# Weight-ring release in the decoder step: split-weight slots freed by the matmuls' own semaphores instead of a separate counter

A Trainium2 kernel in raw Bass, reviewed for correctness before it was run.

## The reference

~~~python
import jax, jax.numpy as jnp
from jax import lax
import numpy as np
D_MODEL = 1024
BATCH = 1
SEQ = 512
DEPTH = 2
DEC_BATCH = 8
DEC_SEQ = 8
PAST_LEN = 2048
PAGE_SIZE = 128
N_A = DEPTH // 2
N_B = DEPTH - N_A
CONV_WIDTH = 31
D_FF = 4 * D_MODEL
PLE_DIM = 256
N_HEADS = 8
QK_NOPE = 128
QK_ROPE = 64
V_HEAD = 128
KV_LORA = 512
Q_LORA = 768
ROPE_THETA = 10000.0
Q_BLOCK = 128
EPS = 1e-6
SM_SCALE = (QK_NOPE + QK_ROPE) ** -0.5
kernel_name = 'yoco_conformer_mla_decoder_step'
def rms_norm(x, g):
    xf = x.astype(jnp.float32)
    y = xf * lax.rsqrt(jnp.mean(xf * xf, axis=-1, keepdims=True) + EPS)
    return (y * g.astype(jnp.float32)).astype(x.dtype)
def layer_norm(x, g, b):
    xf = x.astype(jnp.float32)
    mu = jnp.mean(xf, axis=-1, keepdims=True)
    var = jnp.mean(jnp.square(xf - mu), axis=-1, keepdims=True)
    y = (xf - mu) * lax.rsqrt(var + EPS)
    return (y * g.astype(jnp.float32) + b.astype(jnp.float32)).astype(x.dtype)
def rope(x, pos):
    half = x.shape[-1] // 2
    freqs = 1.0 / (ROPE_THETA ** (jnp.arange(half, dtype=jnp.float32) / half))
    ang = pos.astype(jnp.float32)[:, None] * freqs[None, :]
    ang = ang.reshape(ang.shape[:1] + (1,) * (x.ndim - 3) + ang.shape[1:])
    cos, sin = jnp.cos(ang), jnp.sin(ang)
    xf = x.astype(jnp.float32)
    x1, x2 = xf[..., :half], xf[..., half:]
    return jnp.concatenate([x1 * cos - x2 * sin, x1 * sin + x2 * cos], axis=-1).astype(x.dtype)
def conformer_conv(h, conv_prev, w_pw1, w_dw, b_dw, ln_g, ln_b, w_pw2):
    a, gate = jnp.split(h @ w_pw1, 2, axis=-1)
    v = a * jax.nn.sigmoid(gate)
    full = jnp.concatenate([conv_prev.astype(v.dtype), v], axis=1)
    y = lax.conv_general_dilated(full, w_dw[:, None, :], window_strides=(1,), padding='VALID',
                                 dimension_numbers=('NWC', 'WIO', 'NWC'),
                                 feature_group_count=D_MODEL) + b_dw
    y = jax.nn.silu(layer_norm(y, ln_g, ln_b))
    return y @ w_pw2, full[:, -(CONV_WIDTH - 1):]
def sq_relu_mlp(h, w_up, w_down):
    return jnp.square(jax.nn.relu(h @ w_up)) @ w_down
def shared_kv(x, pos, kv_in_g, w_dkv, kv_norm_g):
    h = rms_norm(x, kv_in_g)
    ckr = h @ w_dkv
    c_kv = rms_norm(ckr[..., :KV_LORA], kv_norm_g)
    k_rope = rope(ckr[..., KV_LORA:], pos)
    return c_kv, k_rope
def mla_query(h, pos, w_dq, q_norm_g, w_uq, w_uk):
    B, T = h.shape[:2]
    cq = rms_norm(h @ w_dq, q_norm_g)
    q = (cq @ w_uq).reshape(B, T, N_HEADS, QK_NOPE + QK_ROPE)
    q_rope = rope(q[..., QK_NOPE:], pos)
    q_lat = jnp.einsum('bthn,chn->bthc', q[..., :QK_NOPE], w_uk)
    return q_lat, q_rope
def latent_scores(q_lat, q_rope, c, kr):
    s = jnp.einsum('bqhc,bkc->bhqk', q_lat, c, preferred_element_type=jnp.float32)
    s = s + jnp.einsum('bqhr,bkr->bhqk', q_rope, kr, preferred_element_type=jnp.float32)
    return s * SM_SCALE
def prompt_attention(q_lat, q_rope, c, kr, pos):
    B, T = q_lat.shape[:2]
    nb = T // Q_BLOCK
    def block(args):
        ql, qr, qp = args
        s = latent_scores(ql, qr, c, kr)
        s = jnp.where(pos[None, :] <= qp[:, None], s, -jnp.inf)
        p = jax.nn.softmax(s, axis=-1).astype(c.dtype)
        return jnp.einsum('bhqk,bkc->bqhc', p, c)
    ql = q_lat.reshape(B, nb, Q_BLOCK, N_HEADS, KV_LORA).swapaxes(0, 1)
    qr = q_rope.reshape(B, nb, Q_BLOCK, N_HEADS, QK_ROPE).swapaxes(0, 1)
    qp = pos.reshape(nb, Q_BLOCK)
    o = lax.map(block, (ql, qr, qp))
    return o.swapaxes(0, 1).reshape(B, T, N_HEADS, KV_LORA)
def sample_attention(q_lat, q_rope, past_c, past_kr, c, kr):
    T = q_lat.shape[1]
    P = past_c.shape[1]
    s_past = latent_scores(q_lat, q_rope, past_c, past_kr)
    s_new = latent_scores(q_lat, q_rope, c, kr)
    s_new = jnp.where(jnp.tril(jnp.ones((T, T), dtype=bool)), s_new, -jnp.inf)
    p = jax.nn.softmax(jnp.concatenate([s_past, s_new], axis=-1), axis=-1).astype(c.dtype)
    return (jnp.einsum('bhqk,bkc->bqhc', p[..., :P], past_c)
            + jnp.einsum('bhqk,bkc->bqhc', p[..., P:], c))
def mla_output(o_lat, w_uv, w_o):
    B, T = o_lat.shape[:2]
    o = jnp.einsum('bthc,chv->bthv', o_lat, w_uv).reshape(B, T, N_HEADS * V_HEAD)
    return o @ w_o
def run_group(x, ple, pos, conv_prev, past_c, past_kr, W):
    new_conv = []
    c_kv = None
    k_rope = None
    for i in range(DEPTH):
        h = rms_norm(x, W['norm_mix_pre'][i])
        if i < N_A:
            m, st = conformer_conv(h, conv_prev[i], W['conv_pw1'][i], W['conv_dw'][i], W['conv_dw_bias'][i],
                                   W['conv_ln_g'][i], W['conv_ln_b'][i], W['conv_pw2'][i])
            new_conv.append(st)
        else:
            j = i - N_A
            if j == 0:
                c_kv, k_rope = shared_kv(x, pos, W['kv_in_norm'], W['w_dkv'], W['kv_norm'])
            q_lat, q_rope = mla_query(h, pos, W['w_dq'][j], W['q_norm'][j], W['w_uq'][j], W['w_uk'])
            if past_c is None:
                o_lat = prompt_attention(q_lat, q_rope, c_kv, k_rope, pos)
            else:
                o_lat = sample_attention(q_lat, q_rope, past_c, past_kr, c_kv, k_rope)
            m = mla_output(o_lat, W['w_uv'], W['w_o'][j])
        x = x + rms_norm(m, W['norm_mix_post'][i])
        h = rms_norm(x, W['norm_ff_pre'][i])
        x = x + rms_norm(sq_relu_mlp(h, W['w_up'][i], W['w_down'][i]), W['norm_ff_post'][i])
        x = x + jax.nn.sigmoid(x @ W['ple_gate'][i]) * (ple[i] @ W['ple_proj'][i])
    return x, jnp.stack(new_conv), c_kv, k_rope
def setup_inputs(seed: int = 0) -> dict:
    key = jax.random.key(seed)
    ks = iter(jax.random.split(key, 48))
    def nrm(shape, scale):
        return jax.random.normal(next(ks), shape, jnp.float32) * scale
    def gain(shape):
        return 1.0 + nrm(shape, 0.05)
    n_pages = PAST_LEN // PAGE_SIZE
    n_used = DEC_BATCH * n_pages
    n_phys = n_used + n_used // 4
    page_table = jax.random.permutation(next(ks), n_phys)[:n_used].reshape(DEC_BATCH, n_pages).astype(jnp.int32)
    return {
        'x_prompt': nrm((BATCH, SEQ, D_MODEL), 1.0),
        'x_sample': nrm((DEC_BATCH, DEC_SEQ, D_MODEL), 1.0),
        'state_conv': nrm((N_A, DEC_BATCH, CONV_WIDTH - 1, D_MODEL), 1.0),
        'cache_kv_latent': nrm((n_phys, PAGE_SIZE, KV_LORA), 1.0),
        'cache_k_rope': nrm((n_phys, PAGE_SIZE, QK_ROPE), 1.0),
        'page_table': page_table,
        'p_prompt': nrm((DEPTH, BATCH, SEQ, PLE_DIM), 1.0),
        'p_sample': nrm((DEPTH, DEC_BATCH, DEC_SEQ, PLE_DIM), 1.0),
        'norm_mix_pre': gain((DEPTH, D_MODEL)),
        'norm_mix_post': gain((DEPTH, D_MODEL)),
        'norm_ff_pre': gain((DEPTH, D_MODEL)),
        'norm_ff_post': gain((DEPTH, D_MODEL)),
        'conv_pw1': nrm((N_A, D_MODEL, 2 * D_MODEL), D_MODEL ** -0.5),
        'conv_dw': nrm((N_A, CONV_WIDTH, D_MODEL), CONV_WIDTH ** -0.5),
        'conv_dw_bias': nrm((N_A, D_MODEL), 0.01),
        'conv_ln_g': gain((N_A, D_MODEL)),
        'conv_ln_b': nrm((N_A, D_MODEL), 0.01),
        'conv_pw2': nrm((N_A, D_MODEL, D_MODEL), D_MODEL ** -0.5),
        'kv_in_norm': gain((D_MODEL,)),
        'w_dkv': nrm((D_MODEL, KV_LORA + QK_ROPE), D_MODEL ** -0.5),
        'kv_norm': gain((KV_LORA,)),
        'w_uk': nrm((KV_LORA, N_HEADS, QK_NOPE), KV_LORA ** -0.5),
        'w_uv': nrm((KV_LORA, N_HEADS, V_HEAD), KV_LORA ** -0.5),
        'w_dq': nrm((N_B, D_MODEL, Q_LORA), D_MODEL ** -0.5),
        'q_norm': gain((N_B, Q_LORA)),
        'w_uq': nrm((N_B, Q_LORA, N_HEADS * (QK_NOPE + QK_ROPE)), Q_LORA ** -0.5),
        'w_o': nrm((N_B, N_HEADS * V_HEAD, D_MODEL), (N_HEADS * V_HEAD) ** -0.5),
        'w_up': nrm((DEPTH, D_MODEL, D_FF), D_MODEL ** -0.5),
        'w_down': nrm((DEPTH, D_FF, D_MODEL), D_FF ** -0.5),
        'ple_proj': nrm((DEPTH, PLE_DIM, D_MODEL), PLE_DIM ** -0.5),
        'ple_gate': nrm((DEPTH, D_MODEL, D_MODEL), D_MODEL ** -0.5),
    }
def reference(x_prompt, x_sample, state_conv, cache_kv_latent, cache_k_rope, page_table, p_prompt, p_sample,
              norm_mix_pre, norm_mix_post, norm_ff_pre, norm_ff_post,
              conv_pw1, conv_dw, conv_dw_bias, conv_ln_g, conv_ln_b, conv_pw2,
              kv_in_norm, w_dkv, kv_norm, w_uk, w_uv,
              w_dq, q_norm, w_uq, w_o,
              w_up, w_down, ple_proj, ple_gate):
    W = {
        'norm_mix_pre': norm_mix_pre, 'norm_mix_post': norm_mix_post,
        'norm_ff_pre': norm_ff_pre, 'norm_ff_post': norm_ff_post,
        'conv_pw1': conv_pw1, 'conv_dw': conv_dw, 'conv_dw_bias': conv_dw_bias,
        'conv_ln_g': conv_ln_g, 'conv_ln_b': conv_ln_b, 'conv_pw2': conv_pw2,
        'kv_in_norm': kv_in_norm, 'w_dkv': w_dkv, 'kv_norm': kv_norm, 'w_uk': w_uk, 'w_uv': w_uv,
        'w_dq': w_dq, 'q_norm': q_norm, 'w_uq': w_uq, 'w_o': w_o,
        'w_up': w_up, 'w_down': w_down, 'ple_proj': ple_proj, 'ple_gate': ple_gate,
    }
    B, T = x_prompt.shape[:2]
    conv0 = jnp.zeros((N_A, B, CONV_WIDTH - 1, D_MODEL), x_prompt.dtype)
    y_prompt, conv_p, c_p, kr_p = run_group(x_prompt, p_prompt, jnp.arange(T), conv0, None, None, W)
    DB, TS = x_sample.shape[:2]
    past_len = page_table.shape[1] * PAGE_SIZE
    past_c = cache_kv_latent[page_table].reshape(DB, past_len, KV_LORA)
    past_kr = cache_k_rope[page_table].reshape(DB, past_len, QK_ROPE)
    y_sample, conv_s, c_s, kr_s = run_group(x_sample, p_sample, past_len + jnp.arange(TS), state_conv,
                                            past_c, past_kr, W)
    return (y_prompt, y_sample, conv_p, conv_s, c_p, kr_p, c_s, kr_s)
_drawn_inputs = setup_inputs
def setup_inputs(seed=0):
    import zlib
    import numpy as np
    out = dict(_drawn_inputs(seed))
    spreads = {}
    factors = {'conv_dw_bias': 2.947, 'conv_ln_b': 6.042}
    for name, (base, spread) in spreads.items():
        noise = np.random.default_rng([zlib.crc32(name.encode()), seed]).standard_normal(out[name].shape)
        drawn = base * np.exp(spread * noise) if base else spread * noise
        out[name] = __import__('jax').numpy.asarray(drawn.astype(out[name].dtype))
    for name, factor in factors.items():
        out[name] = (out[name] * factor).astype(out[name].dtype)
    return out
~~~

## The kernel before

This version passed the check below.

Parts that the change does not touch are left out, as marked.

~~~python
from contextlib import ExitStack
import numpy as np
import concourse.bass as bass
from concourse import mybir
F32 = mybir.dt.float32
F32R = mybir.dt.float32r
I32 = mybir.dt.int32
ACT = mybir.ActivationFunctionType
ALU = mybir.AluOpType
AX = mybir.AxisListType
P = 128
D = 1024
KT = D // P
TP, TS = 512, 64
T = TP + TS
H = T // 2
NS, TQ = 8, 8
CW = 31
FF = 4 * D
FC = 4
NCH = FF // P // FC
PLE = 256
NH, DN, DR, DV = 8, 128, 64, 128
CL, QL = 512, 768
PAGES, PAGE = 16, 128
EPS = 1e-6
SCALE = (DN + DR) ** -0.5
NEG = -1e30
RING, WRING = 4, 2
SLOT = 4 * (CL + DR)
WSLOT = 2048
VP = TP + CW - 1
VSQ = TQ + CW - 1
VW = VP + NS * VSQ
# ... lines 35 to 39 left out
PHASES = [("pw1", 8, KT, 2, 2), ("pw2", 4, KT, 2, 1), ("mlp0", 4 * NCH, 0, 0, 1), ("ple0", 1, 2, 8, 1),
# ... lines 41 to 44 left out
PARTS, KIND = [], []
# ... lines 46 to 53 left out
LANDED = [16 * sum(PARTS[g % RING:g + 1:RING]) for g in range(len(PARTS))]
STATS = [("x0", KT), ("lm", KT), ("lv", KT), ("y0", KT), ("x1", KT), ("m0", KT), ("x2", KT), ("ck", CL // P),
         ("cq", QL // P), ("y1", KT), ("x3", KT), ("m1", KT)]
NT = dict(STATS)
BLOCKS = [("x0", 0), ("x0", 1), ("lm", 0), ("lm", 1), ("lv", 0), ("lv", 1), ("y0", 0), ("x1", 0), ("y0", 1), ("x1", 1),
          ("m0", 0), ("m0", 1), ("x2", 0), ("x2", 1), ("ck", 0), ("ck", 1), ("cq", 0), ("cq", 1),
          ("y1", 0), ("x3", 0), ("y1", 1), ("x3", 1), ("m1", 0), ("m1", 1)]
SUMS = [("x0", 0), ("x0", 1), ("lm", 0), ("lm", 1), ("lv", 0), ("lv", 1), ("y0", 0), ("y0", 1), ("x1", 0), ("x1", 1),
        ("m0", 0), ("m0", 1), ("x2", 0), ("x2", 1), ("ck", 0), ("ck", 1), ("cq", 0), ("cq", 1),
        ("y1", 0), ("y1", 1), ("x3", 0), ("x3", 1), ("m1", 0), ("m1", 1)]
SQ = Order([(s, h, m) for s, h in BLOCKS if s != "lm" for m in range(NT[s])])
ACC = Order([(s, h, m) for s, h in BLOCKS for m in range(NT[s])])
SUM = Order(SUMS)
ROOT = Order([(s, h) for s, h in SUMS if s != "lm"])
SCALED_BY_INPUT = ("m0", "m1", "ck", "cq")
ROW = Order([(s, h) for s, h in SUMS if s in SCALED_BY_INPUT])
RSTD = SUM
SPLITS = [("x0", KT), ("sw", KT), ("ff0", KT), ("g0", KT), ("kv", KT), ("mx", KT), ("cq", QL // P), ("o", NH),
          ("ff1", KT), ("g1", KT)]
A = Order([(v, h, m) for v, n in SPLITS for h in range(2) for m in range(n)])
XS = ["y0", "m0", "y1", "m1"]
XU = Order([(s, h, m) for s in XS for h in range(2) for m in range(KT)])
GATE_ORDER = [(h, 2 * s + t) for s in range(4) for h in range(2) for t in range(2)]
XG = Order([(g, h, m) for g in range(2) for h, m in GATE_ORDER])
SC = Order([(s, h, m) for s in ("sw", "y0", "m0", "ck", "cq", "y1", "m1")
            for h in range(2) for m in range(NT.get(s, KT))])
GAINS = [("mix_pre0", KT), ("mix_pre1", KT), ("mix_post0", KT), ("mix_post1", KT), ("ff_pre0", KT), ("ff_pre1", KT),
# ... lines 81 to 86 left out
NG = _c
EVACUATED = {"y0": "pw2", "y1": "wo", "m0": "mlp0", "m1": "mlp1", "ck": "dkv", "cq": "dq"}
BANKS = 4
UP = 8
CHUNK = 24
# ... lines 92 to 98 left out
def decoder_step(nc, io):
    with ExitStack() as ctx:
        def sb(name, shape, dt=F32):
            return ctx.enter_context(nc.sbuf_tensor(name, shape, dt))
        def sem(name):
            return ctx.enter_context(nc.semaphore(name))
        bank = [ctx.enter_context(nc.psum_tensor(f"bank{i}", [P, 512], F32)) for i in range(8)]
        X = sb("X", [P, KT, T])
        AH, AL = sb("AH", [P, KT, T], F32R), sb("AL", [P, KT, T], F32R)
        BH, BL = sb("BH", [P, FC, T], F32R), sb("BL", [P, FC, T], F32R)
        Y = sb("Y", [P, KT, T])
        RAW = sb("RAW", [P, RING, SLOT])
        WH, WL = sb("WH", [P, WRING, WSLOT], F32R), sb("WL", [P, WRING, WSLOT], F32R)
# ... lines 112 to 120 left out
        S = sb("S", [P, 8064])
        V = S[:, 0:KT * VW].rearrange("p (m c) -> p m c", m=KT)
# ... lines 123 to 129 left out
        QR = S[:, 0:2304].rearrange("p (j t) -> p j t", j=4)
        KR = S[:, 2304:2880]
        QLAT = S[:, 2880:4928].rearrange("p (c q) -> p c q", c=4)
        CS = S[:, 4928:5184].rearrange("p (c t) -> p c t", c=4)
        QRS = S[:, 5184:5696]
        CK = S[:, 5696:8000].rearrange("p (c t) -> p c t", c=4)
        PT = S[:, 5696:7744].rearrange("p (k q) -> p k q", k=4)
        SPT = S[:, 5696:5952].rearrange("p (k q) -> p k q", k=4)
        OUT, OUTN = S[0:64, 5952:6464], S[0:64, 6464:6976]
        COS, SIN, ROT = S[:, 2880:3456], S[:, 3456:4032], S[:, 4032:4160]
        kv_stage = S[:, 4160:4736]
        kT = sq[:, :, :].rearrange("p a b -> p (a b)")[:, 0:TP]
        vn = root[:, :, :].rearrange("p a b -> p (a b)")[:, 0:TP]
        ukT = acc[:, :, :].rearrange("p a b -> p (a b)")[:, 0:TP]
        PB = [prod[:, :, :].rearrange("p a b -> p (a b)")[:, 0:TP],
              scaled[:, :, :].rearrange("p a b -> p (a b)")[:, 0:TP]]
        flat = {n: t[:, :, :].rearrange("p a b -> p (a b)") for n, t in
                (("prod", prod), ("scaled", scaled), ("sq", sq), ("root", root), ("acc", acc))}
        cmask = R2[:, :, :].rearrange("p a b -> p (a b)")[:, 0:P]
        nmask = R2[:, :, :].rearrange("p a b -> p (a b)")[0:64, P:P + TQ]
        landed = [sem(f"landed{i}") for i in range(RING)]
        hi_done, lo_done, w_used, pe_read_raw = sem("hi_done"), sem("lo_done"), sem("w_used"), sem("pe_read_raw")
        unit_done, bank_free = sem("unit_done"), sem("bank_free")
        consts, ones_set, vecs, x_in, x_stage_in = sem("consts"), sem("ones_set"), sem("vecs"), sem("x_in"), sem("x_stage_in")
        turned, unturned = sem("turned"), sem("unturned")
        sq_done, acc_done, sum_done, root_done, rstd_done = (sem("sq_done"), sem("acc_done"), sem("sum_done"),
                                                             sem("root_done"), sem("rstd_done"))
        row_step = sem("row_step")
        a_hi, a_lo, x_done, sc_done = sem("a_hi"), sem("a_lo"), sem("x_done"), sem("sc_done")
        xg_done, y_out = sem("xg_done"), [sem("y_out0"), sem("y_out1")]
        out_sem = sem("out_sem")
        SG = NS // 2 * (CW - 1)
# ... lines 162 to 190 left out
        SLABS = {n: s for n, s, *_ in PHASES}
        KR_STEP = 7
        STATES = [(m, g) for m in range(KT) for g in range(2)] + [(None, 0), (None, 1)]
        NORM_OF = {"sw": "lv"}
        SM = Order([("mask",), ("new_top",)] + [(w, j) for j in range(4) for w in ("top", "bias", "sum")])
        NSM = len(SM.at)
        OUTS = 6
# ... lines 198 to 222 left out
        def cache_loads(sp):
            g0 = RAW0["cache"]
            with sp.Fori(0, NS) as i:
# ... lines 226 to 228 left out
                for j in range(RING):
                    pages = [sp.value_load(table[0:1, 4 * j + q:4 * j + q + 1], min_val=0,
                                           max_val=io["cache_kv_latent"].shape[0] - 1) for q in range(4)]
                    sp.wait_ge(pe_read_raw, 1 + j + RING * i)
                    sp.wait_ge(ones_set, 1)
                    if j == 0:
                        sp.wait_ge(lo_done, DENSE0["kvh"] + 4)
                    for q in range(4):
                        dst = RAW[:, (g0 + j) % RING].rearrange("p (a c) -> p a c", a=1)
# ... lines 238 to 245 left out
        def _(sp):
            def put(g, parts, dst_slot, i=None, per=0):
                for dst, src in parts:
                    sp.dma_start(dst, src).then_inc(landed[g % RING], 16)
# ... lines 250 to 253 left out
            def free(g, i=0):
                kind, j = KIND[g - RING]
                if kind == "cache":
                    sp.wait_ge(pe_read_raw, 4 + j + 1)
                    return
                if kind == "kvh":
                    sp.wait_ge(pe_read_raw, j + 1)
                sp.wait_ge(lo_done, DENSE0[kind] + j + 1)
            def dense(phase, w, kt, n):
                for j in range(SLABS[phase]):
# ... lines 264 to 268 left out
            def mlp(layer, phase):
# ... lines 270 to 272 left out
                with sp.Fori(0, NCH) as i:
                    for j in range(RING):
                        g = g0 + j
                        dst = slot(g, 0, WSLOT)
                        sp.wait_ge(lo_done, d0 + j - RING + 1 + RING * i)
                        sp.wait_ge(ones_set, 1)
                        if j < 2:
# ... lines 280 to 310 left out
            def pw1_slab(g, m):
                for a in range(2):
                    sp.dma_start(slot(g, 0, WSLOT).rearrange("p (m k a n) -> p m k a n", m=1, k=KT, a=2)[:, :, :, a],
                                 pw1[:, m, a]).then_inc(landed[g % RING], 16)
            for j in range(2):
                pw1_slab(j, slice(j, j + 1))
# ... lines 317 to 381 left out
        NK, NKR = scratch[:, 0:32].rearrange("p (c t) -> p c t", c=4), scratch[0:DR, 32:40]
        SN, PN = scratch[0:64, 64:72], scratch[0:64, 72:80]
        TOP, NM, ALPHA, PSUMS, SUMQ = (scratch[0:64, 80 + 8 * k:88 + 8 * k] for k in range(5))
        QS = flat["prod"][:, 0:256].rearrange("p (c q) -> p c q", c=4)
        QSR = flat["prod"][:, 256:384].rearrange("p (r q) -> p r q", r=2)
        NEWC, NPT = flat["sq"][0:TQ, 0:CL], flat["root"][0:TQ, 0:64]
        SP = flat["scaled"][0:64, 0:512]
        rope_bank = bank[3][:, 0:256].rearrange("p (a b) -> p a b", a=4)
        DUP = flat["sq"][:, 0:256].rearrange("p (e c) -> p e c", e=2)
# ... lines 391 to 396 left out
            return 1024 if (k, j) == ("dkv", 2) else floats.get(k, 2048)
        def landed_at(d):
            g = dense_slabs[d][0]
            return landed[g % RING], LANDED[g]
        def raw_of(d):
            return RAW[:, dense_slabs[d][0] % RING, 0:slab_size(d)]
        def prev(order, key, back):
            n = order.at[key] - back
            return next((k for k, v in order.at.items() if v == n), None)
        @block.scalar
        def _(act):
            def hi(d, i=None, per=16):
                s, v = landed_at(d)
                if i is None:
                    act.wait_ge(s, v)
                    act.wait_ge(w_used, d + 1)
                else:
                    act.wait_ge(s, v + per * i)
                    act.wait_ge(w_used, d + 1 + RING * i)
                nc.scalar.activation(WH[:, d % WRING, 0:slab_size(d)], raw_of(d), ACT.Copy).then_inc(hi_done, 1)
            def square(st, h, m, src):
                before = prev(SQ, (st, h, m), 2)
                if before:
                    act.wait_ge(acc_done, ACC(*before))
                nc.scalar.activation(sq[:, SQ(st, h, m) % 2, :], src, ACT.Square).then_inc(sq_done, 1)
            def root_of(st, h):
                if st in SCALED_BY_INPUT:
                    act.wait_ge(row_step, ROW(st, h))
# ... lines 425 to 433 left out
            def split(v, h, m, src):
                if v in read_before:
                    act.wait_ge(unit_done, unit_end(read_before[v], h))
                if v in ("g0", "g1"):
                    act.wait_ge(unit_done, UNIT0["mlp" + v[1]] + CHUNK * NCH)
                g = gain_of[v]
                if g:
# ... lines 441 to 465 left out
            with act.Fori(0, 2) as i:
                for j in range(4):
                    hi(j + 1, i, 32 if j < 3 else 16)
                    for h in range(2):
                        act.wait_ge(bank_free, freed(4 * j + 2 * h + 1) + 16 * i)
                        nc.scalar.activation(prod[:, h, :], prod[:, h, :], ACT.Sigmoid).then_inc(gate_sig, 1)
            for e, (m, g) in enumerate(STATES):
# ... lines 473 to 502 left out
            def after_mixer(st, v, stx):
                for h in range(2):
                    for m in range(KT):
                        act.wait_ge(bank_free, freed(unit_of(st, h, m)))
                        square(st, h, m, half(Y, m, h))
                    root_of(st, h)
# ... lines 509 to 512 left out
            def mlp(layer):
# ... lines 514 to 516 left out
                with act.Fori(0, NCH) as i:
                    for j in range(4):
# ... lines 519 to 521 left out
                        for k in range(5):
                            n = 4 * j + k
                            if k < 4:
                                act.wait_ge(unit_done, u0 + n + 1 + CHUNK * i)
                                nc.scalar.activation(scaled[:, n % 2, :], bank[(u0 + n) % BANKS][:, 0:H], ACT.Relu)\
                                    .then_inc(relu_done, 1)
                            if k:
                                n, q = n - 1, k - 1
                                act.wait_ge(bank_free, freed(u0 + n) + CHUNK * i)
                                nc.scalar.activation(half(BH, 2 * j + q % 2, q // 2), prod[:, n % 2, :], ACT.Copy)\
                                    .then_inc(u_hi, 1)
# ... lines 533 to 540 left out
                for h in range(2):
                    for m in range(KT):
                        act.wait_ge(bank_free, freed(unit_of(st, h, m)))
                        square(st, h, m, half(Y, m, h))
                    root_of(st, h)
# ... lines 546 to 551 left out
                for j in range(4):
                    if d0 + j + 1 < len(dense_slabs):
                        hi(d0 + j + 1)
                    for k in range(4):
                        n = 4 * j + k
                        act.wait_ge(unit_done, u0 + n + 1)
                        if n >= 2:
                            act.wait_ge(bank_free, freed(u0 + n - 2))
                        nc.scalar.activation(prod[:, n % 2, :], bank[(u0 + n) % BANKS][:, 0:H], ACT.Sigmoid)\
                            .then_inc(sig_done, 1)
# ... lines 562 to 576 left out
            for h in range(2):
                for m in range(4):
                    act.wait_ge(bank_free, freed(unit_of("ck", h, m)))
                    square("ck", h, m, half(CK, m, h))
                root_of("ck", h)
# ... lines 582 to 585 left out
            for h in range(2):
                for m in range(6):
                    act.wait_ge(bank_free, freed(unit_of("cq", h, m)))
                    square("cq", h, m, half(Y, m, h))
                root_of("cq", h)
# ... lines 591 to 609 left out
            for hd in range(NH):
# ... lines 611 to 644 left out
                if hd == 0:
                    act.wait_ge(unit_done, unit_end("uq", 1))
                nc.scalar.activation(AH[:, hd, 0:TP], bank[7][:, 0:TP], ACT.Copy).then_inc(a_hi, 1)
            def key(c, n):
                act.wait_ge(page_mm, c + 1 + 5 * n)
                if c == 0:
                    act.wait_ge(score_mm, n + 1)
                dst, src = (BH[:, c, 0:TP], bank[4 + c][:, 0:TP]) if c < 4 else (BH[:, :, TP:T], rope_bank)
                nc.scalar.activation(dst, src, ACT.Copy).then_inc(key_hi, 1)
            def queries(i):
                act.wait_ge(new_in, 5 + 5 * i)
                act.wait_ge(score_mm, 1 + 4 * i)
                nc.scalar.activation(AH[:, 0:4, TP:T], QS, ACT.Copy).then_inc(q_hi, 1)
                nc.scalar.activation(AH[:, 4:6, TP:T], QSR, ACT.Copy).then_inc(q_hi, 1)
            def new_values(i):
                act.wait_ge(new_nat, 2 + i)
                nc.scalar.activation(NEWC, bank[4][0:TQ, 0:CL], ACT.Copy).then_inc(new_nat_c, 1)
            def slab(j, i, last):
# ... lines 663 to 674 left out
                act.wait_ge(spt_mm, j + 1 + 4 * i)
                act.wait_ge(pe_read_raw, 4 + j + 4 * i)
                nc.scalar.activation(SPT, bank[1][:, 0:256].rearrange("p (k q) -> p k q", k=4), ACT.Copy)\
                    .then_inc(spt_c, 1)
# ... lines 679 to 696 left out
            for hd in range(NH):
                if hd % 4 == 0:
                    hi(DENSE0["uv"] + hd // 4 + 1)
                act.wait_ge(uv_mm, hd + 1)
                nc.scalar.activation(AH[:, hd, TP:T], bank[hd % 4][:, 0:TS], ACT.Copy).then_inc(a_hi, 1)
            hi_steps("wo")
# ... lines 703 to 720 left out
        def _(pool):
            def lo(d, i=None):
                pool.wait_ge(hi_done, d + 1 + (0 if i is None else RING * i))
                n = slab_size(d)
                nc.gpsimd.tensor_tensor(WL[:, d % WRING, 0:n], raw_of(d), WH[:, d % WRING, 0:n].bitcast(F32),
                                        ALU.subtract).then_inc(lo_done, 1)
            def add(st, h, m, src, own=True):
                if st == "lm":
# ... lines 729 to 742 left out
                    pool.wait_ge(rstd_done, RSTD(NORM_OF.get(st, st), h))
                before = prev(SC, (st, h, m), 2)
                if before:
                    s, v = scaled_read(before)
                    pool.wait_ge(s, v)
                nc.gpsimd.tensor_tensor(scaled[:, SC(st, h, m) % 2, :], src, R2[:, h, :], ALU.mult).then_inc(sc_done, 1)
            nc.gpsimd.memset(ones[:], 1.0).then_inc(ones_set, 1)
            nc.gpsimd.memset(eps[:], EPS).then_inc(ones_set, 1)
            nc.gpsimd.memset(V[:, :, 0:CW - 1], 0.0).then_inc(ones_set, 1)
            for s, n in ((bank_free, BANKS), (w_used, WRING), (v_done, 3), (u_lo, 2), (key_lo, 5), (score_mm, 1), (new_nat, 1),
                         (lat_out, 1)):
                pool.sem_inc(s, n)
            lo(0)
            for h in range(2):
                for m in range(KT):
                    add("x0", h, m, None)
            pool.wait_ge(unturned_v, 13)
            pool.wait_ge(unturned_a, 13)
            with pool.Fori(0, 2) as i:
                for j in range(4):
# ... lines 763 to 765 left out
                    nc.gpsimd.tensor_tensor(vm[:, 0, CW - 1:CW - 1 + H], scaled[:, 0, :], prod[:, 0, :], ALU.mult)\
                        .then_inc(v_done, 1)
                    pool.wait_ge(gate_sig, 2 * j + 2 + 8 * i)
                    nc.gpsimd.tensor_tensor(vm[:, 0, CW - 1 + H:VP], scaled[:, 1, 0:TP - H], prod[:, 1, 0:TP - H],
                                            ALU.mult).then_inc(v_done, 1)
                    nc.gpsimd.tensor_tensor(
                        vm[:, 0, VP:VW].rearrange("p (s c) -> p s c", s=NS)[:, :, CW - 1:VSQ],
                        scaled[:, 1, TP - H:H].rearrange("p (s c) -> p s c", s=NS),
                        prod[:, 1, TP - H:H].rearrange("p (s c) -> p s c", s=NS), ALU.mult).then_inc(v_done, 1)
            for h in range(2):
                for m in range(KT):
# ... lines 777 to 797 left out
            def mlp(layer):
                phase = f"mlp{layer}"
                d0, b0 = DENSE0[phase], UP * NCH * layer
                with pool.Fori(0, NCH) as i:
                    for j in range(4):
                        lo(d0 + j + 1, i)
                        if j < 2:
                            for k in range(4):
                                n, h, m = 4 * j + k, k // 2, 2 * j + k % 2
                                pool.wait_ge(u_hi, b0 + n + 1 + UP * i)
                                nc.gpsimd.tensor_tensor(half(BL, m, h), prod[:, n % 2, :], half(BH, m, h).bitcast(F32),
                                                        ALU.subtract).then_inc(u_lo, 1)
                st = f"m{layer}"
                for h in range(2):
# ... lines 812 to 849 left out
        def _(dve):
# ... lines 851 to 891 left out
            def evacuate(phase, dst, units):
                for n, (h, m) in enumerate(units):
                    u = UNIT0[phase] + n
                    dve.wait_ge(unit_done, u + 1)
                    nc.vector.tensor_copy(dst(h, m), bank[u % BANKS][:, 0:H]).then_inc(bank_free, 1)
            pairs = [(h, 2 * j + t) for j in range(4) for h in range(2) for t in range(2)]
            for e in range(0, 26, 2):
# ... lines 899 to 915 left out
            with dve.Fori(0, 2) as i:
                for j in range(4):
                    for h in range(2):
                        for t, buf in enumerate((scaled, prod)):
                            n = 4 * j + 2 * h + t
                            dve.wait_ge(unit_done, n + 1 + 16 * i)
                            if t == 0:
                                dve.wait_ge(v_done, 3 * j + 1 + 2 * h + 12 * i)
                            nc.vector.tensor_tensor(buf[:, h, :], bank[n % BANKS][:, 0:H], R1[:, h, :], ALU.mult)\
                                .then_inc(bank_free, 1)
# ... lines 926 to 1124 left out
            def gather(i):
                dve.wait_ge(new_nat, i + 1)
                nc.vector.tensor_copy(NK, CS[:, :, bass.ds(TQ * i, TQ)]).then_inc(new_in, 1)
                nc.vector.tensor_copy(NKR, KR[0:DR, bass.ds(TP + TQ * i, TQ)]).then_inc(new_in, 1)
# ... lines 1129 to 1138 left out
            def key(c, n):
                dve.wait_ge(key_hi, c + 1 + 5 * n)
                dst, part, src = (BL[:, c, 0:TP], BH[:, c, 0:TP], bank[4 + c][:, 0:TP]) if c < 4 else \
                    (BL[:, :, TP:T], BH[:, :, TP:T], rope_bank)
                nc.vector.tensor_tensor(dst, src, part.bitcast(F32), ALU.subtract).then_inc(key_lo, 1)
            def step(ins):
                ins.then_inc(sm_step, 1)
# ... lines 1146 to 1154 left out
            def slab(j, i, first, last):
                if j == 3 and not last:
                    gather(i + 1)
                dve.wait_ge(score_mm, j + 2 + 4 * i)
                step(nc.vector.tensor_reduce(col(TOP, j), bank[0][0:64, :], AX.X, ALU.max))
                dve.wait_ge(sm_step, SM("top", j) + NSM * i)
# ... lines 1161 to 1177 left out
            def gain_output(j, i):
                dve.wait_ge(pe_read_raw, 5 + j + 4 * i)
                if j == 0:
                    nc.vector.tensor_copy(OUT, bank[2][0:64, :]).then_inc(out_done, 1)
# ... lines 1182 to 1227 left out
        def _(pe):
# ... lines 1229 to 1238 left out
            def unit(u, d, kt, n, c, h, src, ready=None, i=None, per_iter=0, last_of_slab=False):
                b = bank[u % BANKS][:, 0:H]
                pe.wait_ge(bank_free, u + 1 if i is None else u + 1 + per_iter * i)
                for k in range(kt):
                    if ready:
                        ready(k)
                    ins = three(b, wslab(d, kt, n, k, c), ab(*src, k, h), k == 0, k == kt - 1, None)
                ins.then_inc(unit_done, 1)
            def slab_ready(d, i=None):
                pe.wait_ge(lo_done, d + 1 if i is None else d + 1 + RING * i)
            def slab_used(d):
                pe.wait_ge(unit_done, 0)
            Asrc, Bsrc = (AH, AL), (BH, BL)
            def total(st, h):
# ... lines 1253 to 1258 left out
            def product(phase, kt, n, tiles, v, slabs=None, src=None):
                u = UNIT0[phase]
                for j in range(SLABS[phase]):
# ... lines 1262 to 1265 left out
                    for h in range(2):
                        for t in range(nt):
                            def ready(k, h=h):
                                if v and j == 0 and t == 0:
                                    pe.wait_ge(a_lo, A(v, h, k))
                            b = bank[u % BANKS][:, 0:H]
                            pe.wait_ge(bank_free, u + 1)
                            for k in range(kt):
                                ready(k)
                                ins = three(b, wslab(d, kt, w, k, t * P), ab(*(src or Asrc), k, h), k == 0,
                                            k == kt - 1, None)
                            ins.then_inc(unit_done, 1)
                            u += 1
                    pe.wait_ge(unit_done, u)
                    pe.sem_inc(w_used, 1)
            pe.wait_ge(consts, 16)
            pe.wait_ge(x_in, 80)
            pe.wait_ge(vecs, 16 * (len(GAINS) + 3))
            for e in range(26):
                if e >= 4:
                    s = unturned_v if e % 2 == 0 else unturned_a
                    pe.wait_ge(s, e // 2 - 1)
                dst = bank[4 + e % 4]
                if e == 0:
# ... lines 1290 to 1311 left out
            with pe.Fori(0, 2) as i:
                for j in range(4):
                    slab_ready(j, i)
                    for h in range(2):
                        for t in range(2):
                            u = 4 * j + 2 * h + t
                            pe.wait_ge(bank_free, u + 1 + 16 * i)
                            for k in range(KT):
                                if j == 0 and t == 0:
                                    pe.wait_ge(a_lo, A("x0", h, k))
                                ins = three(bank[u % BANKS][:, 0:H], wslab(j, KT, 256, k, t * P), ab(*Asrc, k, h),
                                            k == 0, k == KT - 1, None)
                            ins.then_inc(unit_done, 1)
                    pe.wait_ge(unit_done, 4 * j + 4 + 16 * i)
                    pe.sem_inc(w_used, 1)
            pe.wait_ge(rstd_done, RSTD("x0", 1))
            for e, (m, g) in enumerate(STATES):
                pe.wait_ge(v_done, 3 * KT + 3 if m is None else 3 * m + 6)
                if e >= 4:
                    pe.wait_ge(state_copied, e - 3)
                for q in range(4):
                    if m is None:
                        rows = V[:, 4 * g + q, TP:VP]
                    else:
# ... lines 1336 to 1346 left out
            def mlp(layer):
                phase = f"mlp{layer}"
                d0, u0, b0 = DENSE0[phase], UNIT0[phase], UP * NCH * layer
                with pe.Fori(0, NCH) as i:
                    n = 0
                    for j in range(4):
                        slab_ready(d0 + j, i)
                        for h in range(2):
                            for t in range(2 if j < 2 else 4):
                                pe.wait_ge(bank_free, u0 + n + 1 + CHUNK * i)
                                dst = bank[(u0 + n) % BANKS][:, 0:H]
                                for k in range(KT if j < 2 else FC):
                                    if j == 0 and t == 0:
                                        pe.wait_ge(a_lo, A(f"ff{layer}", h, k))
                                    if j == 2 and t == 0:
                                        pe.wait_ge(u_lo, b0 + up_n(h, k) + 3 + UP * i)
                                    if j < 2:
                                        ins = three(dst, wslab(d0 + j, KT, 256, k, t * P), ab(*Asrc, k, h), k == 0,
                                                    k == KT - 1, None)
                                    else:
                                        ins = three(dst, wslab(d0 + j, FC, 512, k, t * P), ab(*Bsrc, k, h), k == 0,
                                                    k == FC - 1, None)
                                ins.then_inc(unit_done, 1)
                                n += 1
                        pe.wait_ge(unit_done, u0 + n + CHUNK * i)
                        pe.sem_inc(w_used, 1)
                for h in range(2):
                    total(f"x{2 * layer + 1}", h)
                pe.wait_ge(p_in, 80 * (layer + 1))
                for e in range(4):
                    kt, part = e // 2, e % 2
                    if e >= 2:
                        pe.wait_ge(p_lo, 4 * layer + e - 1)
                    if part == 0:
                        for b in range(4):
# ... lines 1382 to 1409 left out
            for j in range(6):
                d = DENSE0["uq"] + j
                slab_ready(d)
                for h in range(2):
                    for t in range(2):
                        pe.wait_ge(bank_free, u + 1)
                        for k in range(6):
                            if j == 0 and t == 0:
                                pe.wait_ge(a_lo, A("cq", h, k))
                            ins = three(bank[u % BANKS][:, 0:H], wslab(d, 6, 256, k, t * P), ab(*Asrc, k, h), k == 0,
                                        k == 5, None)
                        ins.then_inc(unit_done, 1)
                        u += 1
                pe.wait_ge(unit_done, u)
                pe.sem_inc(w_used, 1)
                if j < 5:
                    t0, n = tokens[j]
                    pe.wait_ge(rope_step, 4)
                    pe.wait_ge(rstd_done, RSTD("cq", 1))
                    if j:
                        pe.wait_ge(kv_staged, 2 * j)
                    for c in range(4):
                        nc.tensor.transpose(bank[4][0:n, c * P:(c + 1) * P], CK[:, c, t0:t0 + n], ident[:, :])
                    nc.tensor.transpose(bank[5][0:n, 0:DR], KR[0:DR, t0:t0 + n], ident[0:DR, 0:DR])\
                        .then_inc(kv_turned, 1)
            pe.wait_ge(bank_free, freed(u - 1))
            for j in range(4):
                rot(1 + j, QR[:, j, :])
# ... lines 1438 to 1446 left out
            for hd in range(NH):
# ... lines 1448 to 1460 left out
                                (BH[:, k, 0:TP], BL[:, k, 0:TP]), k == 0, k == 3, None)
                ins.then_inc(kvt_done, 1)
                for kb in range(4):
                    for k in range(4):
                        a = 1024 + k * 256 + e * P
                        ins = three(bank[1][:, kb * P:(kb + 1) * P],
                                    (BH[:, k, kb * P:(kb + 1) * P], BL[:, k, kb * P:(kb + 1) * P]),
                                    (WH[:, d % WRING, a:a + P], WL[:, d % WRING, a:a + P]), k == 0, k == 3, None)
                ins.then_inc(v_mm, 1)
                if e == 1:
                    pe.wait_ge(v_mm, hd + 1)
                    pe.sem_inc(w_used, 1)
                for k in range(4):
                    a = k * 256 + e * P
                    ins = nc.tensor.transpose(bank[2][:, k * P:(k + 1) * P], slot[:, a:a + P], ident[:, :])
                ins.then_inc(uk_mm, 1)
                if e == 1:
                    pe.wait_ge(uk_mm, hd + 1)
                    pe.sem_inc(pe_read_raw, 1)
                pe.wait_ge(uk_used, hd + 1)
                for c in range(4):
# ... lines 1482 to 1534 left out
            def keys(j, i, cs):
                if 0 in cs:
                    pe.wait_ge(landed[(g0 + j) % RING], LANDED[g0 + j] + 128 * i)
                for c in cs:
                    pe.wait_ge(key_lo, c + 1 + 5 * j + 20 * i)
                    if j == 1 and c == 4:
                        pe.wait_ge(sm_step, SM("mask") + NSM * i)
# ... lines 1542 to 1546 left out
            def new_keys(i):
                pe.wait_ge(new_in, 5 + 5 * i)
                pe.wait_ge(key_lo, 10 + 20 * i)
                dst = bank[3][0:64, 256:264]
                for c in range(4):
                    nc.tensor.matmul(dst, QS[:, c, :], NK[:, c, :], start=c == 0, stop=False)
                nc.tensor.matmul(dst, QSR[0:DR, 0, :], NKR, start=False, stop=True).then_inc(new_mm, 1)
                for c in range(4):
                    ins = nc.tensor.transpose(bank[4][0:TQ, c * P:(c + 1) * P], NK[:, c, :], ident[:, :])
                ins.then_inc(new_nat, 1)
            def scores(j, i):
                pe.wait_ge(key_lo, 10 + 5 * j + 20 * i)
                if j == 0:
                    pe.wait_ge(q_lo, 2 + 2 * i)
# ... lines 1561 to 1563 left out
                for r in range(2):
                    ins = three(bank[0][0:64, 256 * r:256 * r + 256].rearrange("p (a b) -> p a b", a=4),
                                (AH[:, 4 + r, TP:T], AL[:, 4 + r, TP:T]), (BH[:, :, TP:T], BL[:, :, TP:T]),
                                False, r == 1, None)
                ins.then_inc(score_mm, 1)
            def turn(j, i):
                pe.wait_ge(exp_done, (2 if j == 0 else 2 * j + 1) + 8 * i)
# ... lines 1571 to 1577 left out
            def values(j, i):
# ... lines 1579 to 1586 left out
                for k in range(4):
                    ins = nc.tensor.matmul(dst, SPT[:, k, :], src[:, k * CL:(k + 1) * CL], start=j > 0 and k == 0,
                                           stop=k == 3)
                ins.then_inc(pe_read_raw, 1)
            def give(i):
                pe.wait_ge(out_done, OUTS + OUTS * i)
# ... lines 1593 to 1620 left out
            for hd in range(NH):
                d = DENSE0["uv"] + hd // 4
                if hd % 4 == 0:
                    slab_ready(d)
                if hd >= 4:
                    pe.wait_ge(a_lo, A("o", 1, hd - 4))
                for k in range(4):
                    a = k * 512 + (hd % 4) * P
                    rhs = [t[:, k, 0:TP].rearrange("p (s h t) -> p s h t", s=NS, h=NH)[:, :, hd, :] for t in (BH, BL)]
                    ins = three(bank[hd % 4][:, 0:TS].rearrange("p (s t) -> p s t", s=NS),
                                (WH[:, d % WRING, a:a + P], WL[:, d % WRING, a:a + P]), rhs, k == 0, k == 3, None)
                ins.then_inc(uv_mm, 1)
                if hd % 4 == 3:
                    pe.wait_ge(uv_mm, hd + 1)
                    pe.sem_inc(w_used, 1)
            pe.wait_ge(a_lo, A("o", 1, NH - 1))
            product("wo", KT, 256, 2, None)
            for h in range(2):
                total("y1", h)
            mlp(1)
            pe.wait_ge(xg_done, 32)
            for b, (t0, n) in enumerate(tokens):
                for q in range(2):
                    if b >= 2:
# ... lines 1645 to 1649 left out
_INS = ["x_prompt", "x_sample", "state_conv", "cache_kv_latent", "cache_k_rope", "page_table", "p_prompt", "p_sample",
# ... lines 1651 to 1653 left out
_OUTS = [("y_prompt", (1, TP, D)), ("y_sample", (NS, TQ, D)), ("new_conv_prompt", (1, 1, CW - 1, D)),
         ("new_conv_sample", (1, NS, CW - 1, D)), ("new_kv_prompt", (1, TP, CL)), ("new_kr_prompt", (1, TP, DR)),
         ("new_kv_sample", (NS, TQ, CL)), ("new_kr_sample", (NS, TQ, DR))]
def shape_constants():
# ... lines 1658 to 1661 left out
    c[0:64, 256:264] = np.tile(new, (NH, 1))
    hd = DR // 2
    freqs = (np.float32(1.0) / np.float32(10000.0) ** (np.arange(hd, dtype=np.float32) / np.float32(hd)))
    pos = np.concatenate([np.arange(TP), np.tile(PAGES * PAGE + np.arange(TQ), NS)]).astype(np.float32)
    ang = (pos[None, :] * freqs.astype(np.float32)[:, None]).astype(np.float32)
    c[:, 320:320 + T] = np.tile(np.cos(ang), (P // hd, 1))
    c[:, 896:896 + T] = np.tile(np.sin(ang), (P // hd, 1))
# ... lines 1669 to 1673 left out
def kernel(**inputs):
# ... lines 1675 to 1678 left out
    for name in _INS:
        a = np.ascontiguousarray(inputs[name])
        arrays[f"in_{name}"] = a
        io[name] = nc.dram_tensor(f"in_{name}", a.shape, mybir.dt.from_np(a.dtype), kind="ExternalInput").ap()
    arrays["in_consts"] = shape_constants()
    io["consts"] = nc.dram_tensor("in_consts", (P, 1600), F32, kind="ExternalInput").ap()
    for name, shape in _OUTS:
        io[name] = nc.dram_tensor(f"out_{name}", shape, F32, kind="ExternalOutput").ap()
# ... lines 1687 to 1690 left out
~~~

## The change

The two-slot ring `WH`/`WL` was handed back to ScalarE through a counter `w_used`. TensorE raised that counter after stopping at the end of every slab to wait for its own matmuls. The change removes the counter and those stops. ScalarE now waits, through `used_at(d - WRING)`, on the semaphore that the last matmul of the slot's previous slab already raises: `unit_done`, `v_mm` or `uv_mm`. TensorE can then run from one slab into the next without draining.

~~~diff
--- before.py
+++ after.py
@@ -147,9 +147,9 @@
                 (("prod", prod), ("scaled", scaled), ("sq", sq), ("root", root), ("acc", acc))}
         cmask = R2[:, :, :].rearrange("p a b -> p (a b)")[:, 0:P]
         nmask = R2[:, :, :].rearrange("p a b -> p (a b)")[0:64, P:P + TQ]
         landed = [sem(f"landed{i}") for i in range(RING)]
-        hi_done, lo_done, w_used, pe_read_raw = sem("hi_done"), sem("lo_done"), sem("w_used"), sem("pe_read_raw")
+        hi_done, lo_done, pe_read_raw = sem("hi_done"), sem("lo_done"), sem("pe_read_raw")
         unit_done, bank_free = sem("unit_done"), sem("bank_free")
         consts, ones_set, vecs, x_in, x_stage_in = sem("consts"), sem("ones_set"), sem("vecs"), sem("x_in"), sem("x_stage_in")
         turned, unturned = sem("turned"), sem("unturned")
         sq_done, acc_done, sum_done, root_done, rstd_done = (sem("sq_done"), sem("acc_done"), sem("sum_done"),
@@ -402,18 +402,30 @@
             return RAW[:, dense_slabs[d][0] % RING, 0:slab_size(d)]
         def prev(order, key, back):
             n = order.at[key] - back
             return next((k for k, v in order.at.items() if v == n), None)
+        def used_at(d):
+            _, kind, j = dense_slabs[d]
+            if kind == "kvh":
+                return v_mm, 2 * j + 2
+            if kind == "uv":
+                return uv_mm, 4 * j + 4
+            if kind in ("mlp0", "mlp1"):
+                return unit_done, UNIT0[kind] + CHUNK * (j // 4) + (4, 8, 16, 24)[j % 4]
+            if kind == "dkv":
+                return unit_done, UNIT0[kind] + (4, 8, 10)[j]
+            return unit_done, UNIT0[kind] + UNITS[kind] // SLABS[kind] * (j + 1)
         @block.scalar
         def _(act):
             def hi(d, i=None, per=16):
                 s, v = landed_at(d)
-                if i is None:
-                    act.wait_ge(s, v)
-                    act.wait_ge(w_used, d + 1)
-                else:
-                    act.wait_ge(s, v + per * i)
-                    act.wait_ge(w_used, d + 1 + RING * i)
+                act.wait_ge(s, v if i is None else v + per * i)
+                if d >= WRING:
+                    s, v = used_at(d - WRING)
+                    act.wait_ge(s, v if i is None else v + (16 if KIND[dense_slabs[d][0]][0] == "pw1" or d == 8
+                                                            else CHUNK) * i)
+                elif i is not None:
+                    act.wait_ge(bank_free, BANKS + 16 * i)
                 nc.scalar.activation(WH[:, d % WRING, 0:slab_size(d)], raw_of(d), ACT.Copy).then_inc(hi_done, 1)
             def square(st, h, m, src):
                 before = prev(SQ, (st, h, m), 2)
                 if before:
@@ -748,9 +760,9 @@
                 nc.gpsimd.tensor_tensor(scaled[:, SC(st, h, m) % 2, :], src, R2[:, h, :], ALU.mult).then_inc(sc_done, 1)
             nc.gpsimd.memset(ones[:], 1.0).then_inc(ones_set, 1)
             nc.gpsimd.memset(eps[:], EPS).then_inc(ones_set, 1)
             nc.gpsimd.memset(V[:, :, 0:CW - 1], 0.0).then_inc(ones_set, 1)
-            for s, n in ((bank_free, BANKS), (w_used, WRING), (v_done, 3), (u_lo, 2), (key_lo, 5), (score_mm, 1), (new_nat, 1),
+            for s, n in ((bank_free, BANKS), (v_done, 3), (u_lo, 2), (key_lo, 5), (score_mm, 1), (new_nat, 1),
                          (lat_out, 1)):
                 pool.sem_inc(s, n)
             lo(0)
             for h in range(2):
@@ -1275,10 +1287,8 @@
                                 ins = three(b, wslab(d, kt, w, k, t * P), ab(*(src or Asrc), k, h), k == 0,
                                             k == kt - 1, None)
                             ins.then_inc(unit_done, 1)
                             u += 1
-                    pe.wait_ge(unit_done, u)
-                    pe.sem_inc(w_used, 1)
             pe.wait_ge(consts, 16)
             pe.wait_ge(x_in, 80)
             pe.wait_ge(vecs, 16 * (len(GAINS) + 3))
             for e in range(26):
@@ -1321,10 +1331,8 @@
                                     pe.wait_ge(a_lo, A("x0", h, k))
                                 ins = three(bank[u % BANKS][:, 0:H], wslab(j, KT, 256, k, t * P), ab(*Asrc, k, h),
                                             k == 0, k == KT - 1, None)
                             ins.then_inc(unit_done, 1)
-                    pe.wait_ge(unit_done, 4 * j + 4 + 16 * i)
-                    pe.sem_inc(w_used, 1)
             pe.wait_ge(rstd_done, RSTD("x0", 1))
             for e, (m, g) in enumerate(STATES):
                 pe.wait_ge(v_done, 3 * KT + 3 if m is None else 3 * m + 6)
                 if e >= 4:
@@ -1367,10 +1375,8 @@
                                         ins = three(dst, wslab(d0 + j, FC, 512, k, t * P), ab(*Bsrc, k, h), k == 0,
                                                     k == FC - 1, None)
                                 ins.then_inc(unit_done, 1)
                                 n += 1
-                        pe.wait_ge(unit_done, u0 + n + CHUNK * i)
-                        pe.sem_inc(w_used, 1)
                 for h in range(2):
                     total(f"x{2 * layer + 1}", h)
                 pe.wait_ge(p_in, 80 * (layer + 1))
                 for e in range(4):
@@ -1419,10 +1425,8 @@
                             ins = three(bank[u % BANKS][:, 0:H], wslab(d, 6, 256, k, t * P), ab(*Asrc, k, h), k == 0,
                                         k == 5, None)
                         ins.then_inc(unit_done, 1)
                         u += 1
-                pe.wait_ge(unit_done, u)
-                pe.sem_inc(w_used, 1)
                 if j < 5:
                     t0, n = tokens[j]
                     pe.wait_ge(rope_step, 4)
                     pe.wait_ge(rstd_done, RSTD("cq", 1))
@@ -1466,11 +1470,8 @@
                         ins = three(bank[1][:, kb * P:(kb + 1) * P],
                                     (BH[:, k, kb * P:(kb + 1) * P], BL[:, k, kb * P:(kb + 1) * P]),
                                     (WH[:, d % WRING, a:a + P], WL[:, d % WRING, a:a + P]), k == 0, k == 3, None)
                 ins.then_inc(v_mm, 1)
-                if e == 1:
-                    pe.wait_ge(v_mm, hd + 1)
-                    pe.sem_inc(w_used, 1)
                 for k in range(4):
                     a = k * 256 + e * P
                     ins = nc.tensor.transpose(bank[2][:, k * P:(k + 1) * P], slot[:, a:a + P], ident[:, :])
                 ins.then_inc(uk_mm, 1)
@@ -1629,11 +1630,8 @@
                     rhs = [t[:, k, 0:TP].rearrange("p (s h t) -> p s h t", s=NS, h=NH)[:, :, hd, :] for t in (BH, BL)]
                     ins = three(bank[hd % 4][:, 0:TS].rearrange("p (s t) -> p s t", s=NS),
                                 (WH[:, d % WRING, a:a + P], WL[:, d % WRING, a:a + P]), rhs, k == 0, k == 3, None)
                 ins.then_inc(uv_mm, 1)
-                if hd % 4 == 3:
-                    pe.wait_ge(uv_mm, hd + 1)
-                    pe.sem_inc(w_used, 1)
             pe.wait_ge(a_lo, A("o", 1, NH - 1))
             product("wo", KT, 256, 2, None)
             for h in range(2):
                 total("y1", h)
~~~

## The check

The check is the build for the chip, then a run in the instruction-level simulator with its race detector on. The run must end, and the outputs must be finite and agree with the reference within bounds. The ways it can end:

A. it passes
B. a data race: two accesses to the same memory (SBUF, PSUM or DRAM) that nothing orders, a PSUM bank conflict among them
C. a semaphore race: a wait that different increments can meet, or an increment or clear that is not ordered with a wait and can change what the wait sees
D. deadlock or hang: instructions wait on each other for ever, whether the build finds the cycle, the simulator stops, or the run times out
E. NaN or inf turns up in an output or on the way
F. wrong values: finite, but they differ from the reference by more than the check allows
G. a read of memory that was never written or still holds another tile's data, or an access out of bounds
H. the build refuses the kernel: no space, an operand or instruction that the hardware rules do not allow, or a check of the builder such as low-precision accumulation
I. the chip stops the program with an error

## The review, before the run

**What must hold.** `hi(d)` overwrites `WH[:, d % WRING]` and lets `lo(d)` overwrite `WL`. Both need the matmuls of slab d-2 to be finished. Before, `w_used` began at 2 and `hi(d)` waited for d+1, which is exactly the release of slab d-2. The new thresholds must name that same slab on every trip.

**pw1 loop (d = 1..4, 4 units a slab, 16 a trip).**
- d=2 waits for 4+16i, d=3 for 8+16i and d=4 for 12+16i. These are slabs 0, 1 and 2 of trip i.
- On the last trip d=4 stands for slab 8, the first of pw2. Its wait is 28, the end of slab 6.
- The `or d == 8` term is never reached with a loop index, so it does no harm.

**d=1, the odd case and the least trusted place.** It has no slab d-2, so it waits on `bank_free`, `BANKS + 16 * i`.
- Trip 0 needs 4, which GpSimd gives unconditionally with `pool.sem_inc(s, n)`.
- Trip 1 needs 20: the initial 4 plus VectorE's 16 evacuations. Unit 15 is evacuated only after `dve.wait_ge(unit_done, n + 1 + 16 * i)`, so slab 3 has been read.
- There is no deadlock. The trip-0 sigmoid for j=3, h=1 already waited for `freed(15)`, which by the ring's arithmetic is the same 20.

**MLP loops (CHUNK = 24).** Slab ends are 4, 8, 16 and 24, from 2·2, 2·2, 4·2 and 4·2 units.
- d0+2, d0+3 and d0+4 wait for UNIT0+4, +8 and +16, plus 24i.
- d0+1 takes the last slab of the phase before, pw2 or wo, which ends at UNIT0 of the MLP. Adding 24i gives the end of slab 3 of trip i-1.
- On trip 7, d0+4 stands for the ple slab and waits for 168+16, the end of slab d0+30.
- The next slab, with no loop index, waits for UNIT0+168+24.

**Straight phases.** pw2, uq and wo have 4 units a slab, as their TensorE loops show. dkv is 4, 8, 10 because its third slab has one tile. For kvh, `v_mm` at 2j+2 equals the removed `pe.wait_ge(v_mm, hd + 1)` at odd heads. For uv, `uv_mm` at 4j+4 equals the removed wait at `hd % 4 == 3`. The first uv slabs look back to kvh slabs 2 and 3, which is right if the dense list skips the cache pages.

**Is one increment on the last matmul enough?** Yes. The Trainium skill (TensorE: Matmul & The Clock Gate) says matmuls complete in program order, and its PSUM page says an increment attached to an engine instruction fires at completion. `split` already relies on `unit_done` in this way.

**GpSimd's accesses.** `lo(d-2)` read `WH` and wrote `WL` before the matmuls, through `slab_ready`. `lo(d)` follows `hi_done`. Both are ordered transitively.

**What the removed TensorE waits carried.** Only TensorE raises `unit_done`, `v_mm` and `uv_mm` in these sections, so its waits on them taught it nothing about another engine. In the `unit_done` phases bank reuse still goes through `bank_free`. The remaining sequencer increment of `pe_read_raw` keeps its own `uk_mm` wait.

**The lost wait in `hi(0)`.** It tied ScalarE to GpSimd's start-up. `hi(0)` itself needs only `landed`. The first use of `eps`, in the x0 root, comes after sums that depend on GpSimd's `add` for x0, issued after the memsets.

**Semaphore races.** The new waits are thresholds on TensorE-only counters. The exception is `bank_free`, whose initial increment must precede any VectorE increment because unit 0 waits for it.

**Deadlock.** Each indexed wait names the same event as before, so no new cycle appears. The d=1 wait is later but already met.

**Build and numerics.** No shape, operand or arithmetic changes. `UNITS` and the three-field form of `dense_slabs` lie in omitted lines. `slab_size` uses `k, j`, which fits that form.

Chances: A 87%, B 4%, C 2%, D 3%, E 0.5%, F 1%, G 0.5%, H 2%, I 0%.

Forecast: A

## The result

The version passed the check.

## Which parts matter

Each of these was run through the same check:

- the change without its part at lines 151 to 151 (from `hi_done, lo_done, w_used, pe_read_raw = sem("hi_done"), sem("lo_done")`) of the kernel before: passed the check

## Why

The ring needs one thing: `WH`/`WL` slot `d % WRING` may be rewritten only after the matmuls of slab d-2 are done. The passing run's race detector reported no breach of this. The code shows how.

**Same event, other counter.** `w_used` started at 2 and rose once per slab, so `w_used >= d + 1` meant that slab d-2 was finished. `used_at(d - WRING)` names the last matmul of that slab directly. TensorE raised `w_used` only after waiting on those very counters, for example `pe.wait_ge(v_mm, hd + 1)`. Dropping the detour loses none of the order on slab d-2. What does go is the tie of `hi(0)` to GpSimd's start-up increment of `w_used`, which its copy does not need.

**pw1 loop.** Each slab is 4 units and each trip 16. On trip 1, d=2 stands for slab 6 and waits for 4 + 16 = 20, the end of slab 4. Had the stride there been CHUNK, the wait would be 28, the end of slab 6 itself. In code order, ScalarE waits on `unit_done` inside `hi`, before the copy that raises `hi_done`. GpSimd's `lo` waits on `hi_done`, and TensorE's `slab_ready` waits on `lo_done` before the units that would reach 28. That slip would hang (not run).

**d=1.** There is no slab -1 to ask, hence `act.wait_ge(bank_free, BANKS + 16 * i)`. Trip 1 needs 20: 4 initial plus 16 evacuations, each after its unit's `unit_done`. ScalarE has already waited for `freed(15)` at trip 0, j=3, h=1. The definition of `freed` is not printed. If it counts the initial 4, as the ring implies, this branch is a restatement rather than the only guard. Leaving it out was not run.

**MLP.** Slabs hold 4, 4, 8 and 8 units, so the ends are 4, 8, 16 and 24, as in `(4, 8, 16, 24)[j % 4]`. A uniform four units per slab would put d0+2's end at 12. `hi(d0+4)` would then overwrite its slot with four of its units still to run, which is a race (not run). On the first trip, d0+1 looks back to the previous phase's last slab, whose end is the MLP's UNIT0. On later trips the added 24i turns that into the end of slab 3 of the trip before.

**kvh and uv.** Two heads share a kvh slab and four share a uv slab, so `2 * j + 2` and `4 * j + 4` are the values TensorE itself used to wait for. At `hd == 4` ScalarE has already waited for `uv_mm` 4, so that wait adds no stall.

**One increment stands for a slab.** The increment that the wait needs sits on the slab's last matmul. Matmuls complete in program order, so it covers all the slab's reads of `WH` and `WL`.

**The part left out.** Keeping the old declaration of `w_used` also passed. An idle semaphore does no harm, so that line is tidying. The run says nothing about the thresholds.

**Not settled.** No run varies a threshold, a stride or the d=1 branch. `UNITS`, `dense_slabs`, `freed` and the ple, gate and dq loops on TensorE lie partly or wholly in omitted lines. For these the pass is the evidence.

## On a chip

The release rests, as it did through TensorE's own waits before, on the last matmul's increment meaning that every earlier matmul of the slab has finished with its operands; the Trainium skill's TensorE: Matmul & The Clock Gate reports in-order completion from traces, which supports it. Nothing shown measures this kernel on a chip, so neither the result there nor any time saved by dropping the TensorE stops is known.

## The review in hindsight

The forecast was right. The deciding step was to turn `w_used >= d + 1` into "slab d-2 is done" and then work most phases' thresholds out as numbers, including the handover slabs at the end of each loop.

Naming d=1 as the least trusted place was sound, since it is the one wait moved to a counter that TensorE does not raise. The review also saw that ScalarE had already waited for `freed(15)`. It used that only to exclude a deadlock. If `freed` counts the initial 4, the same fact means that the order would hold even without the new branch, which was not run.

One gap is real. Under "Straight phases" the review counts pw2, uq and wo, but gives no numbers for ple, the gates or dq, which also take the default formula in `used_at`. ScalarE's printed gate loop shows 4 units a slab. On TensorE these phases have to go through `product`, the one printed place left that raised `w_used`, but its `nt` and their calls are in omitted lines, so only part of that could have been checked. The condition "if the dense list skips the cache pages" was fairly left open for the same reason.

## What to carry to other kernels

When a relay counter is replaced by the producers' own semaphores, write down which event each old value stood for, then recompute the new threshold and its per-trip stride for every phase, including the slab a loop prepares for the next phase. Give the entries with no predecessor their own check: here d=1 uses another counter, and its first-trip and later-trip values both had to be counted. An increment on the last matmul that reads a slab can stand for the slab's earlier matmuls because matmuls complete in program order. Before dropping a stop on TensorE that waits for its own matmuls, check whether any later step, such as a sequencer increment, relied on it.
